# A change to a kernel

A Trainium2 kernel in Tile for eight cores. Each change is traced through the code before it is run; then its result is given, and at the end why.

## The inputs

From the reference program:

~~~python
D_MODEL = 1024
BATCH = 1
SEQ = 512
DEPTH = 2
GRID_W = 64
CTX_LEN = 256
N_MIXERS = 3
N_A_LAYERS = (DEPTH + 2) // N_MIXERS
N_B_LAYERS = (DEPTH + 1) // N_MIXERS
N_C_LAYERS = DEPTH // N_MIXERS
BLOCK = 128
WINDOW = 128
BAND = BLOCK + 2 * WINDOW
A_HEAD_DIM = 64
A_HEADS = D_MODEL // A_HEAD_DIM
A_KV_HEADS = A_HEADS // 4
A_GROUP = A_HEADS // A_KV_HEADS
A_Q_DIM = A_HEADS * A_HEAD_DIM
A_KV_DIM = A_KV_HEADS * A_HEAD_DIM
A_QKV_DIM = A_Q_DIM + 2 * A_KV_DIM
CHUNK = 128
B_WIDTH = D_MODEL
B_GROUPS = 8
B_GROUP_W = B_WIDTH // B_GROUPS
C_HEAD_DIM = 128
C_HEADS = D_MODEL // C_HEAD_DIM
C_KV_HEADS = C_HEADS // 2
C_GROUP = C_HEADS // C_KV_HEADS
C_Q_DIM = C_HEADS * C_HEAD_DIM
C_KV_DIM = C_KV_HEADS * C_HEAD_DIM
C_QKV_DIM = C_Q_DIM + 2 * C_KV_DIM
FFN_HIDDEN = int(math.ceil(8 * D_MODEL / 3 / 256)) * 256
ROPE_THETA = 10000.0
RMS_EPS = 1e-6
LN_EPS = 1e-5
NEG_INF = -1e30
kernel_name = 'hybrid_interleaved_dit_prefix_ctx'
_drawn_inputs = setup_float32
def setup_float32(seed: int = 0) -> dict:
    key = jax.random.key(0)
    ks = jax.random.split(key, 24)
    def nrm(k, shape, scale):
        return jax.random.normal(k, shape, jnp.float32) * scale
    d = D_MODEL
    return {
        'x': nrm(ks[0], (BATCH, SEQ, d), 1.0),
        'c': nrm(ks[1], (BATCH, d), 1.0),
        'ctx': nrm(ks[2], (BATCH, CTX_LEN, d), 1.0),
        'c_ctx': nrm(ks[3], (d,), 1.0),
        'ada_w': nrm(ks[4], (DEPTH, d, 6 * d), 0.5 * d ** -0.5),
        'ada_b': nrm(ks[5], (DEPTH, 6 * d), 0.01),
        'norm_g': 1.0 + nrm(ks[6], (DEPTH, 4, d), 0.01),
        'ffn_w_in': nrm(ks[7], (DEPTH, d, 2 * FFN_HIDDEN), d ** -0.5),
        'ffn_w_out': nrm(ks[8], (DEPTH, FFN_HIDDEN, d), FFN_HIDDEN ** -0.5),
        'a_w_qkv': nrm(ks[9], (N_A_LAYERS, d, A_QKV_DIM), d ** -0.5),
        'a_w_o': nrm(ks[10], (N_A_LAYERS, A_Q_DIM, d), A_Q_DIM ** -0.5),
        'a_sink': nrm(ks[11], (N_A_LAYERS, A_HEADS), 0.5),
        'b_w_in': nrm(ks[12], (N_B_LAYERS, d, 2 * B_WIDTH), d ** -0.5),
        'b_b_in': nrm(ks[13], (N_B_LAYERS, 2 * B_WIDTH), 0.01),
        'b_ln_g': 1.0 + nrm(ks[14], (N_B_LAYERS, B_WIDTH), 0.01),
        'b_ln_b': nrm(ks[15], (N_B_LAYERS, B_WIDTH), 0.01),
        'b_w_s': nrm(ks[16], (N_B_LAYERS, B_GROUPS, CHUNK, CHUNK), CHUNK ** -0.5),
        'b_b_s': 1.0 + nrm(ks[17], (N_B_LAYERS, B_GROUPS, CHUNK), 0.02),
        'b_w_o': nrm(ks[18], (N_B_LAYERS, B_WIDTH, d), B_WIDTH ** -0.5),
        'c_w_qkv': nrm(ks[19], (N_C_LAYERS, d, C_QKV_DIM), d ** -0.5),
        'c_w_o': nrm(ks[20], (N_C_LAYERS, C_Q_DIM, d), C_Q_DIM ** -0.5),
        'c_q_g': 1.0 + nrm(ks[21], (N_C_LAYERS, C_HEAD_DIM), 0.01),
        'c_k_g': 1.0 + nrm(ks[22], (N_C_LAYERS, C_HEAD_DIM), 0.01),
    }
def setup_float32(seed=0):
    import zlib
    import numpy as np
    out = dict(_drawn_inputs(seed))
    spreads = {}
    factors = {'norm_g': 6.111,
     'a_sink': 8.0,
     'b_b_in': 44.381,
     'b_ln_g': 64.0,
     'b_ln_b': 64.0,
     'b_b_s': 55.801}
    for name, (base, spread) in spreads.items():
        noise = np.random.default_rng([zlib.crc32(name.encode()), seed]).standard_normal(out[name].shape)
        drawn = base * np.exp(spread * noise) if base else spread * noise
        out[name] = jnp.asarray(drawn.astype(out[name].dtype))
    for name, factor in factors.items():
        out[name] = (out[name] * factor).astype(out[name].dtype)
    return out
def setup_inputs():
    return {k: jnp.asarray(v).astype(jnp.bfloat16) for k, v in setup_float32(0).items()}
~~~

## The kernel

This version passes the check below. Parts that the changes do not touch are left out, as marked.

~~~python
import numpy as np
import ml_dtypes
import concourse.bass as bass
from concourse import mybir
BF = mybir.dt.bfloat16
F32 = mybir.dt.float32
AF = mybir.ActivationFunctionType
ALU = mybir.AluOpType
AX = mybir.AxisListType
GROUPS = [list(range(8))]
A8 = ("core_a", "core_b", "hbm")
D = 1024
NT = 32
FH = 2816
FS = FH // 8
MT = [(0, 128), (128, 128), (256, 96)]
def input_shard_spec():
    return {
        "ada_w": (None, A8, None),
        "c": (None, A8),
        "c_ctx": (A8,),
        "ffn_w_out": (None, A8, None),
        "b_ln_g": (None, A8),
        "b_ln_b": (None, A8),
        "b_w_s": (None, A8, None, None),
        "b_b_s": (None, A8, None),
    }
def _consts():
# ... lines 29 to 32 left out
    cos = np.tile(np.cos(ang).T, (4, 1))
    sin = np.tile(np.sin(ang).T, (4, 1))
    ident = np.eye(128)
# ... lines 36 to 43 left out
    mask_l = np.where(kj >= qi, 0.0, -1e30)
    mask_r = np.where(kj <= qi, 0.0, -1e30)
    sel = np.zeros((128, 512))
# ... lines 47 to 49 left out
    hot = np.zeros((128, 16))
# ... lines 51 to 55 left out
class Merge:
    def __init__(self, bufs):
        self.bufs = bufs
        self.taken = {t: [] for t in bufs}
        self.freed = set()
        self.free = {}
        self.done = {}
        self.warm = None
    def run(self, streams, lag=None):
        lag = lag or [0.0] * len(streams)
        heads = [[next(s, None), s] for s in streams]
        while any(h[0] is not None for h in heads):
            best = None
            for i, (a, _) in enumerate(heads):
# ... lines 70 to 84 left out
                score = st + (lag[i] * dur if dur >= 0.4 else 0.0)
                if best is None or score < best[0] - 1e-9:
                    best = (score, st, i)
            assert best is not None, [h[0] for h in heads]
            _, st, i = best
            eng, dur, needs, key, delay, takes, frees = heads[i][0]
            for t, k in takes:
                self.taken[t].append(k)
            self.freed.update(frees)
            if eng == "PE" and self.warm is not None and st - self.free.get(eng, st) > 0.8:
                self.warm(self, min(int((st - self.free[eng]) * 0.7 / 0.22), 16))
            self.free[eng] = st + dur
            if eng == "Pool" and delay >= 2.0:
                go = max(st + dur + 0.4, self.free.get("DMA", 0.0))
                self.free["DMA"] = go + 1.46
                self.done[key] = go + 1.46 + 0.35
            elif key is not None:
                self.done[key] = st + dur + delay
            heads[i][0] = next(heads[i][1], None)
def step(eng, dur, needs=(), key=None, delay=0.1, takes=(), frees=()):
    return (eng, dur, tuple(needs), key, delay, tuple(takes), tuple(frees))
def kernel(tc, ins, outs):
    ET = mybir.EngineType
    with tc.manual_schedule(engines={ET.PE, ET.DVE, ET.Activation, ET.Pool, ET.SP}):
        _kernel(tc, ins, outs)
def _kernel(tc, ins, outs):
# ... lines 111 to 115 left out
    NCST = cst_np.shape[1]
    I32 = mybir.dt.int32
    loads = []
    M = {}
    def after(i, j):
        tc.add_manual_dep(i.ins, j.ins.name, mybir.DependencyInfo(
            mybir.DependencyClass.Sync, mybir.DependencyReason.DATA), reason="pace")
    def load(dst, src, window=2, gate=None):
        i = nc.sync.dma_start(out=dst, in_=src)
        if gate is not None:
            after(i, gate)
        if len(loads) >= window:
            after(i, loads[-window])
        loads.append(i)
        return i
    with tc.sbuf_pool(name="wts", bufs=1) as P, tc.sbuf_pool(name="work", bufs=1) as W:
        hab = [P.tile([128, 8, 256], BF, name=f"hab{s}") for s in range(2)]
        frb = [P.tile([128, 8, 256], BF, name=f"frb{s}") for s in range(2)]
        mga = P.tile([128, 8, 32], F32, name="mga")
        mgb = P.tile([128, 8, 32], F32, name="mgb")
        mg1 = P.tile([128, 8, 48], F32, name="mg1")
        oa = [P.tile([128, 8, NT], BF, name=f"oa{h}") for h in range(2)]
        ga = [P.tile([128, 8, NT], BF, name=f"ga{h}") for h in range(2)]
        sgs = [P.tile([128, 8, 4], F32, name=f"sgs{h}") for h in range(2)]
        shared = hab + frb + [mga, mgb, mg1] + oa + ga + sgs
        cc_cm = tc.collective(replica_groups=GROUPS, shared_outs=[t[:] for t in shared], sems=21)
        cc = cc_cm.__enter__()
        sem_it = iter(cc.sems)
        def send(out_ap, in_ap, rearrange=None, repeat=None):
            s = next(sem_it)
            kw = dict(rearrange=rearrange) if rearrange else dict(repeat=repeat)
            inc = cc.remote_dma_broadcast_einops(out_ap, in_ap, remote_sem=s, **kw)
            cc.wait_inc(s, inc, acquire=[out_ap])
        early = tc.sbuf_pool(name="early", bufs=1)
        E = early.__enter__()
        cols = P.tile([128, 4], BF, name="cols")
        cst = P.tile([128, NCST], BF, name="cst")
        prm = E.tile([128, 2, 128], BF, name="prm")
        sinkc = P.tile([128, 8], BF, name="sinkc")
        nc.scalar.dma_start(out=cols[:, 0:1], in_=ins["c"].rearrange("b (p o) -> (b p) o", o=1))
        nc.scalar.dma_start(out=cols[:, 1:2], in_=ins["c_ctx"].rearrange("(p o) -> p o", o=1))
        def ada_load(i, q, **kw):
            t = P.tile([128, 2048], BF, name=f"ada{i}{q}", tag="ada", bufs=3)
            load(t[:], ins["ada_w"][i, :, 2048 * q:2048 * q + 2048], **kw)
            return t
        a0 = [ada_load(0, 0, window=99), None, None]
        nc.scalar.dma_start(out=cst[:], in_=cst_d[:, :])
        ident = cst[:, 0:128]
        mask_l = cst[:, 128:256]
        mask_r = cst[:, 256:384]
        sel = cst[:, 384:896]
        hot = cst[:, 896:912]
        xin = [E.tile([128, D], BF, name=f"xin{j}") for j in range(6)]
        xsrc = [ins["x"][0, 128 * j:128 * j + 128, :] for j in range(4)] + \
            [ins["ctx"][0, 128 * j:128 * j + 128, :] for j in range(2)]
        wqkv = E.tile([128, 8, 320], BF, name="wqkv")
# ... lines 172 to 183 left out
        tab = E.tile([128, 1152], F32, name="tab")
# ... lines 185 to 189 left out
        xs = E.tile([64, D], BF, name="xs")
# ... lines 191 to 194 left out
        wo = P.tile([128, 8, D], BF, name="wo")
        wov = ins["a_w_o"][0].rearrange("(k p) n -> p k n", p=128)
        rows = P.tile([128, 3, 128], BF, name="rows")
        ws = P.tile([128, 128], BF, name="ws")
        wb = P.tile([128, 8, 2, 128], BF, name="wb")
        wis, wfs, wf2s = [], [], []
        def load_ffn(i, pool, **kw):
            wis.append(pool.tile([128, 8, 2, FS], BF, name=f"wi{i}"))
            wfs.append(pool.tile([128, 2, D], BF, name=f"wf{i}"))
            wf2s.append(pool.tile([96, D], BF, name=f"wf2{i}"))
            v = ins["ffn_w_in"][i].rearrange("(k p) (j n) -> p k j n", p=128, j=2)
            for q in range(4):
                for j in range(2):
                    load(wis[i][:, 2 * q:2 * q + 2, j], v[:, 2 * q:2 * q + 2, j, bass.ds(pid * FS, FS)], **kw)
                    kw = {}
            load(wfs[i][:], ins["ffn_w_out"][i, 0:256].rearrange("(k p) n -> p k n", p=128))
            load(wf2s[i][:], ins["ffn_w_out"][i, 256:352])
        for q in range(4):
            load(wo[:, 2 * q:2 * q + 2], wov[:, 2 * q:2 * q + 2])
        load_ffn(0, P)
        junk = P.tile([128, 512], BF, name="junk")
        nc.vector.memset(junk[:], 0.0)
        ones = P.tile([128, 128], BF, name="ones")
        nc.vector.memset(ones[:], 1.0)
        onesf = P.tile([128, 128], F32, name="onesf")
        nc.vector.memset(onesf[:], 1.0)
        onesd = P.tile([128, 128], BF, name="onesd")
        nc.vector.memset(onesd[:], 1.0 / D)
        epsf = P.tile([128, NT], F32, name="epsf")
        nc.vector.memset(epsf[:], 1e-6 / 128)
        dummy = P.tile([128, 1], F32, name="dummy")
        mTs = [P.tile([128, 128], BF, name=f"mT{h}") for h in range(2)]
        ess = [P.tile([128, 128], BF, name=f"es{h}") for h in range(2)]
        mns = [P.tile([128, 68], BF, name=f"mn{h}") for h in range(2)]
# ... lines 229 to 232 left out
        def rsqrt(src, n, tag, need, key, scale=None, eps=None, frees=()):
            if scale is not None:
                yield step("DVE", 0.09, need, key + "a", 0.12, frees=frees)
                a = W.tile([128, n], F32, name=tag + "a")
# ... lines 237 to 239 left out
            y = W.tile([128, n], F32, name=tag + "y")
            nc.vector.tensor_scalar(y[:].bitcast(I32), src.bitcast(I32), -0.5, 1597463007.0, op0=ALU.mult, op1=ALU.add)
            yield step("DVE", 0.09, (key + "y",), key + "t", 0.12)
            t = W.tile([128, n], F32, name=tag + "t")
            nc.vector.tensor_mul(t[:], y[:], y[:])
            yield step("DVE", 0.09, (key + "t",), key + "w", 0.12, frees=frees)
            w = W.tile([128, n], F32, name=tag + "w")
            nc.vector.scalar_tensor_tensor(w[:], t[:], RA, src, op0=ALU.mult, op1=ALU.mult)
            q, nm = w, "w"
            for i, (c, m) in enumerate(((R2, w), (R1, w), (R0, y))):
                kk = key if i == 2 else f"{key}q{i}"
                yield step("DVE", 0.09, (key + nm,), kk, 0.12)
                z = W.tile([128, n], F32, name=f"{tag}z{i}")
# ... lines 253 to 255 left out
        def bc_t(r):
            return r.unsqueeze(1).broadcast_to([128, 8, r.shape[1]])
        def bc_d(m, n=NT):
            return m.unsqueeze(2).broadcast_to([128, m.shape[1], n])
        PSB = {"big": 4, "sm": 1, "den": 1, "p0": 1, "p1": 1}
        ps_cm = tc.psum_pool(name="ps", bufs=1)
        PS = ps_cm.__enter__()
        def big(shape, dt=F32):
            return PS.tile(shape, dt, name="big", bufs=PSB["big"])
        def small(shape, dt=F32):
            return PS.tile(shape, dt, name="sm", tag="sm", bufs=1)
        nc.scalar.activation(dummy[:], ones[:, 0:1], AF.Tanh)
        th = P.tile([128, 2], F32, name="th")
        nc.scalar.activation(th[:], cols[:, 0:2], AF.Tanh, scale=0.5)
        sc2 = P.tile([128, 2], F32, name="sc2")
        nc.vector.scalar_tensor_tensor(sc2[:], th[:], 1.0, cols[:, 0:2], op0=ALU.add, op1=ALU.mult)
        silu2 = P.tile([128, 2], BF, name="silu2")
        nc.vector.tensor_scalar(silu2[:], sc2[:], 0.5, None, op0=ALU.mult)
        mp = PS.tile([128, 112], F32, name="mp", tag="den")
        def mod_mms(a, c0, n):
            for j in range(16):
                i = nc.tensor.matmul(mp[:, c0 + n * j:c0 + n * j + n], a[:, 128 * j:128 * j + 128], silu2[:, 0:n],
                                     start=True, stop=True)
            return i
        jk = PS.tile([128, 512], F32, name="jk", tag="p1")
        def keep_warm(n):
            for _ in range(n):
                nc.tensor.matmul(jk[:], junk[:, 0:128], junk[:], start=True, stop=True)
        keep_warm(9)
        mod_mms(a0[0], 0, 2)
        ms_a = P.tile([128, 32], F32, name="ms_a")
        nc.scalar.copy(ms_a[:], mp[:, 0:32])
        send(mga[:], ms_a[:], repeat="R p c -> S p R c")
        xTa = E.tile([128, 8, 768], BF, name="xTa")
        ssq = P.tile([128, 6], F32, name="ssq")
        sqj = E.tile([128, D], BF, name="sqj")
        pc = P.tile([128, 160], F32, name="pc")
        adab = lambda i, j0, j1: pc[:, 48 * i + j0:48 * i + j1]
        ng = lambda i, n: pc[:, 96 + 32 * i + 8 * n:96 + 32 * i + 8 * n + 8]
        rt = P.tile([128, 6], F32, name="rt")
        R = E.tile([128, 768], F32, name="R")
        md0 = P.tile([128, 16, 2], F32, name="md0")
        s_x = P.tile([128, 8, 2], F32, name="s_x")
        wf_ = E.tile([128, 8, 192], F32, name="wf_")
        whi = E.tile([128, 8, 320], BF, name="whi")
        wlo = E.tile([128, 8, 256], BF, name="wlo")
        cf_ = E.tile([128, 8, 64], F32, name="cf_")
        chi = E.tile([128, 8, 192], BF, name="chi")
        clo = E.tile([128, 8, 128], BF, name="clo")
        shc = E.tile([128, 8, 2, 2], BF, name="shc")
        shb = E.tile([128, 2, 8, 128], BF, name="shb")
        bps = P.tile([128, 6], F32, name="bps")
        bq = P.tile([128, 3], F32, name="bq")
        bq8 = P.tile([128, 1], F32, name="bq8")
        v_sb = P.tile([128, 6, 64], BF, name="v_sb")
        kc = P.tile([128, 2, 256], BF, name="kc")
        qr = P.tile([128, 2, 512], BF, name="qr")
        kr = P.tile([128, 2, 512], BF, name="kr")
        def gathered(tag, mg, w):
            mr = P.tile([128, w], F32, name="mr" + tag)
            nc.vector.tensor_reduce(mr[:], mg[:].rearrange("p r c -> p c r"), axis=AX.X, op=ALU.add)
            return mr
        def scale_of(tag, g, sc):
            t = P.tile([128, 8], F32, name=tag)
            nc.vector.scalar_tensor_tensor(t[:], sc, 1.0, g, op0=ALU.add, op1=ALU.mult)
            return t
        def gate_of(tag, g, gv):
            t = P.tile([128, 8], F32, name=tag)
            nc.vector.tensor_mul(t[:], g, gv)
            return t
        def token_tile(j):
            K = f"tr{j}"
# ... lines 328 to 340 left out
        def squares():
            for j in range(6):
                yield step("ACT", 1.05, (f"x{j}",), f"sq{j}", 0.15)
                nc.scalar.activation(sqj[:], xin[j][:], AF.Square, accum_out=ssq[:, j:j + 1])
        def params():
            yield step("PE", 0.25, ("prm",), "pp", 0.15, [("sm", "pp")])
            pp = small([128, 160], BF)
            nc.tensor.transpose(pp[:, 0:96], prm[0:96, 0, :], ident[0:96, 0:96])
            nc.tensor.transpose(pp[:, 96:160], prm[0:64, 1, :], ident[0:64, 0:64])
            yield step("ACT", 0.2, ("pp",), "pc", 0.15, frees=["pp"])
            nc.scalar.copy(pc[:], pp[:])
        def token_scales(j0, n):
            K = f"rt{j0}"
# ... lines 354 to 356 left out
            KR = f"R{j0}"
            yield step("DVE", 0.2 * n, (K,), KR + "d", 0.15)
            dg = E.tile([128, 4, 128], F32, name="dg")
# ... lines 360 to 412 left out
        def project(ps, whl, c0, t0, n, p_):
            for k in range(8):
                i = nc.tensor.matmul(ps, whl[p_][:, k, c0:c0 + 128], xTa[:, k, t0:t0 + n],
                                     start=k == 0 and p_ == 0, stop=k == 7 and p_ == 1)
            return i
        PSQ = {}
        def projections():
            xl4 = tuple(f"xT{j}" for j in range(4))
            yield step("PE", 2.1, xl4 + ("whk", "whk2"), "kp0", 0.1)
            PSQ["k"] = PS.tile([128, 512], F32, name="kp", tag="p0")
# ... lines 423 to 436 left out
            PSQ["q"] = PS.tile([128, 512], F32, name="qp", tag="p1")
# ... lines 438 to 444 left out
        def split(dst, src, K, need):
            yield step("ACT", 0.32, (need,), K + "h", 0.15)
            nc.scalar.copy(dst[0], src)
            yield step("DVE", 0.35, (K + "h",), K, 0.15)
            nc.vector.tensor_sub(dst[1], src, dst[0])
        def scaled(nm, s, ps, Rs, need, bias, scale, frees=()):
            t0 = E.tile([128, 256], F32, name=f"rope0{nm}{s}")
            yield step("DVE", 0.35, need, f"{nm}{s}t0", 0.15, frees=frees)
            nc.vector.tensor_mul(t0[:], ps, Rs)
            yield step("ACT", 0.4, (f"{nm}{s}t0", "bq"), f"{nm}{s}f", 0.15)
            f = t0
            nc.scalar.activation(f[:], t0[:], AF.Identity, bias=bias, scale=scale)
            return f
        def rope(nm, dst, s, scale, bias):
            c = slice(256 * s, 256 * s + 256)
            K = f"{nm}{s}"
# ... lines 461 to 466 left out
            t1 = E.tile([128, 256], F32, name=f"ropea{nm}{s}")
            nc.gpsimd.tensor_mul(t1[:], f[:], cosT[:, c])
            yield step("DVE", 0.35, (K + "rp",), K + "t2", 0.15, frees=[K + "rp"])
            t2 = E.tile([128, 256], F32, name=f"ropeb{nm}{s}")
# ... lines 471 to 475 left out
        def kcs():
            yield step("DVE", 0, ("kcp", "R4"))
            f = yield from scaled("c", 0, PSQ["c"][:], R[:, 512:768], ("kcp",), bq[:, 2:3], 1.0, frees=["kcp"])
            yield from split((kc[:, 0, :], kc[:, 1, :]), f[:], "kc", "c0f")
        def values():
# ... lines 481 to 491 left out
            vb = E.tile([128, 2, 64], F32, name="vb")
            nc.scalar.copy(vb[:], vp[:, 6:8, :])
            yield step("DVE", 0.45, ("vp", "rt4", "vb"), "vr", 0.15, frees=["vp"])
            vr = E.tile([128, 6, 64], F32, name="vr")
# ... lines 496 to 501 left out
        xT = P.tile([128, 2, 8, NT], BF, name="xT")
        sk4 = P.tile([1, 4], BF, name="sk4")
        sk_b = P.tile([128, 4], F32, name="sk_b")
        sk_c = P.tile([4, 1], F32, name="sk_c")
# ... lines 506 to 522 left out
        def layer0_gates():
# ... lines 524 to 530 left out
            ms_b = P.tile([128, 32], F32, name="ms_b")
# ... lines 532 to 536 left out
            md0b = P.tile([128, 32], F32, name="md0b")
# ... lines 538 to 542 left out
        def loader():
# ... lines 544 to 550 left out
            load(rows[0:1, 0, :], ins["b_b_in"][0:1, bass.ds(pid * 128 + 1024, 128)], 4)
            load(rows[0:1, 1, :], ins["b_ln_b"][:, :], 4)
            load(rows[0:1, 2, :], ins["b_b_s"][0], 4)
            load(ws[:], ins["b_w_s"][0, 0], 4)
            early.__exit__(None, None, None)
            late = tc.sbuf_pool(name="late", bufs=1, reuse_waits="tile")
            L = late.__enter__()
            wbo = L.tile([128, 8, D], BF, name="wbo")
            wbov = ins["b_w_o"][0].rearrange("(k p) n -> p k n", p=128)
            for q in range(4):
                load(wbo[:, 2 * q:2 * q + 2], wbov[:, 2 * q:2 * q + 2])
            load_ffn(1, L)
            wbos.append(wbo)
            acts.extend(L.tile([128, 3, 256], BF, name=f"act{h}") for h in range(2))
            fps.extend(L.tile([128, 8, 8, NT], BF, name=f"fp{h}") for h in range(2))
            pools.append(late)
        a1, wbos, pools, acts, fps = [], [], [], [], []
        PASS = ((0, 0), (0, 1), (1, 0))
        oT = P.tile([128, 512], BF, name="oT")
        def attention(h):
            H = f"h{h}"
            mx = P.tile([128, 4, 2], F32, name=f"mx{h}")
            sneed = ("k0", "k1", f"q{h}") + (("h0c",) if h else ())
            for bi in range(2):
# ... lines 575 to 577 left out
                K = f"{H}s{bi}"
# ... lines 579 to 594 left out
            K = H + "c"
# ... lines 596 to 609 left out
            mm = P.tile([128, 4], F32, name=f"mm{h}")
            nc.vector.tensor_max(mm[:], mx[:, :, 0], mx[:, :, 1])
            mn = mns[h]
            m2 = P.tile([128, 4], F32, name=f"m2{h}")
# ... lines 614 to 616 left out
            yield step("PE", 0.1, (H + "mn",), H + "sm", 0.1, [("sm", H + "sm")])
            sm = small([68, 128], BF)
            nc.tensor.transpose(sm[:], mn[:], ident)
            mT = mTs[h]
            yield step("DVE", 0.15, (H + "sm",), H + "mT", 0.1, frees=[H + "sm"])
            nc.vector.tensor_copy(mT[0:68, :], sm[:])
            es = ess[h]
            yield step("ACT", 0.25, (H + "mT",), H + "es", 0.1)
            nc.scalar.activation(es[0:4, :], mT[0:4, :], AF.Exp, bias=sk_c[:])
            op = den = None
            first = True
            for bi in range(2):
                b = 2 * h + bi
                lo, hi = max(0, b - 1), min(4, b + 2)
                tiles = list(range(lo, hi)) + [4, 5]
                nt = len(tiles)
                pTs = [W.tile([128, 5, 128], BF, name=f"pT{h}{hd}", bufs=2) for hd in range(2)]
                keys = []
                for g0 in range(0, nt, 4):
                    grp = tiles[g0:g0 + 4]
                    K = f"{H}t{bi}{g0}"
                    yield step("PE", 0.27 * len(grp), (H + "mT",), K, 0.1, [("big", K + "0"), ("big", K + "1")])
                    sts = [big([128, 512]) for hd in range(2)]
                    for i, g in enumerate(grp):
                        masked = g < 4 and g != b
                        for j, (x, y) in enumerate(PASS + ((2, 2),)):
                            for hd in range(2):
                                r = slice(64 * hd, 64 * hd + 64)
                                u = 2 * bi + hd
                                o = sts[hd][:, 128 * i:128 * i + 128]
                                if j == 3:
                                    kk, qv = sel[r, 128 * u:128 * u + 128], mT[r, :]
                                else:
                                    qv = qr[r, x, 128 * b:128 * b + 128]
                                    kk = kr[r, y, 128 * g:128 * g + 128] if g < 4 else \
                                        kc[r, y, 128 * (g - 4):128 * (g - 4) + 128]
                                nc.tensor.matmul(o, kk, qv, start=j == 0, stop=j == 3 and not masked)
                        if masked:
                            for hd in range(2):
                                nc.tensor.matmul(sts[hd][:, 128 * i:128 * i + 128], mask_l if g < b else mask_r,
                                                 ident, start=False, stop=True)
                    for hd in range(2):
                        yield step("ACT", 0.15 + 0.085 * len(grp), (K,), f"{K}e{hd}", 0.1, frees=[K + str(hd)])
                        nc.scalar.activation(
                            pTs[hd][:, g0:g0 + len(grp), :].rearrange("p a b -> p (a b)"),
                            sts[hd][:, 0:128 * len(grp)], AF.Exp)
                        keys.append(f"{K}e{hd}")
                if first:
                    yield step("PE", 0.1, (H + "es", "k0t0", "k1t0", "q0t0", "q1t0", "v"), H + "d0", 0.0, [(f"p{h}", H + "op"), ("den", H + "den")])
                    op = PS.tile([128, 256], F32, name=f"p{h}", tag=f"p{h}")
                    den = PS.tile([4, 128], F32, name="den", tag="den")
                    nc.tensor.matmul(den[:], ident[:, 0:4], es[:], start=True, stop=False)
                    first = False
                for hd in range(2):
                    r = slice(64 * hd, 64 * hd + 64)
                    u = 2 * bi + hd
                    yield step("PE", 0.11 * nt, keys, f"{H}pv{u}", 0.1)
                    for i, g in enumerate(tiles):
                        nc.tensor.matmul(op[r, 128 * bi:128 * bi + 128], v_sb[:, g, :], pTs[hd][:, i, :],
                                         start=i == 0, stop=i == nt - 1)
                    for i, g in enumerate(tiles):
                        nc.tensor.matmul(den[:], hot[:, 4 * u:4 * u + 4], pTs[hd][:, i, :],
                                         start=False, stop=u == 3 and i == nt - 1)
            yield step("DVE", 0.9, (f"{H}pv3",), H + "rd", 0.1, frees=[H + "den"])
            rd = P.tile([4, 128], BF, name=f"rd{h}")
            with nc.allow_low_precision("softmax normalizer"):
                nc.vector.reciprocal(rd[:], den[:])
            yield step("PE", 0.3, (H + "rd",), H + "rb", 0.1, [("sm", H + "rb")])
            rb = small([128, 256])
            for bi in range(2):
                for hd in range(2):
                    r = slice(64 * hd, 64 * hd + 64)
                    u = 2 * bi + hd
                    nc.tensor.matmul(rb[r, 128 * bi:128 * bi + 128], sel[0:4, 128 * u:128 * u + 64], rd[:],
                                     start=True, stop=True)
            rbs = W.tile([128, 256], F32, name=f"rbs{h}", tag=f"yg{h}")
            yield step("ACT", 0.3, (H + "rb",), H + "rbs", 0.1, frees=[H + "rb"])
            nc.scalar.copy(rbs[:], rb[:])
            yield step("DVE", 0.35, (H + "rbs",), H + "oT", 0.1, frees=[H + "op"])
            nc.vector.tensor_mul(oT[:, 256 * h:256 * h + 256], op[:], rbs[:])
            yield step("Pool", 0.3, (H + "oT",), H + "oa", 1.0)
            send(oa[h][:], oT[:, 256 * h:256 * h + 256].rearrange("p (s t) -> p s t", s=8),
                 rearrange="R p S c -> S p R c")
        def layer1_constants():
            for q in range(3):
                yield step("PE", 1.0, ("late", "loads"), f"m1{q}", 0.1, [("big", "m1")] if q == 0 else ())
                if q == 0:
                    mp1 = big([128, 48])
# ... lines 705 to 708 left out
            n1 = P.tile([128, 48], F32, name="ms1")
# ... lines 710 to 714 left out
            md = P.tile([128, 48], F32, name="md1")
# ... lines 716 to 726 left out
            wsT = P.tile([128, 128], BF, name="wsT")
# ... lines 728 to 732 left out
            lbb = P.tile([128, 128], BF, name="lbb")
# ... lines 734 to 739 left out
            bt = P.tile([128, 128], F32, name="bt")
            nc.scalar.copy(bt[:], btp[:])
            fcol = P.tile([128, 2], F32, name="fcol")
            nc.scalar.copy(fcol[:], cols[:, 2:4])
            M["wsT"], M["bt"], M["fcol"] = wsT, bt, fcol
        hbs = [P.tile([128, 8, NT], BF, name=f"hb{h}") for h in range(2)]
        def rest(h):
            H = f"h{h}"
            yh = None
            def wt(name, shape=(128, 8, NT), dt=F32):
                return W.tile(list(shape), dt, name=f"{name}{h}")
            def proj(w, src, need, T):
                for d2 in range(2):
                    yield step("PE", 0.9, need, H + T + f"y{d2}", 0.1, [(f"p{h}", H + T)] if d2 == 0 else ())
                    if d2 == 0:
                        y = PS.tile([128, 8, NT], F32, name=f"p{h}", tag=f"p{h}")
                    for d in range(4 * d2, 4 * d2 + 4):
                        for k in range(8):
                            nc.tensor.matmul(y[:, d, :], w[:, k, 128 * d:128 * d + 128], src[:, k, :],
                                             start=k == 0, stop=k == 7)
                return y
            def sumsq(src, need, T):
                yield step("ACT", 0.3, need, H + T + "q", 0.15)
                s = wt("sqs", dt=BF)
                nc.scalar.activation(s[:], src, AF.Square)
                yield step("PE", 0.35, (H + T + "q",), H + T + "st", 0.15, [("sm", H + T + "st")])
                st = small([128, NT])
                nc.tensor.matmul(st[:], onesf[:], epsf[:], start=True, stop=False)
                for k in range(8):
                    nc.tensor.matmul(st[:], onesd[:], s[:, k, :], start=False, stop=k == 7)
                r = yield from rsqrt(st[:], NT, f"rs{h}", (H + T + "st",), H + T + "r", frees=[H + T + "st"])
                return r
            def residual(y, ykey, xprev, gm, T, buf, out=None):
                yield step("DVE", 0.34, (ykey, "md0"), H + T + "g", 0.12)
                yg = wt("yg")
                nc.vector.tensor_mul(yg[:], y[:], bc_d(gm))
                r = yield from sumsq(y[:], (ykey,), T)
                yield step("DVE", 0.34, (H + T + "r",), H + T + "yr", 0.12, frees=[buf])
                nc.vector.tensor_mul(yg[:], yg[:], bc_t(r[:]))
                yield step("DVE", 0.34, (H + T + "yr",), H + T + "x", 0.12)
                xn_ = out or P.tile([128, 8, NT], F32, name=f"x{T}{h}")
                nc.vector.tensor_add(xn_[:], yg[:], xprev)
                return xn_
            def modulated(x, xkey, s, sh, T, need=(), by_k=False):
                yield step("DVE", 0.34, (xkey,) + need, H + T + "xm", 0.12)
                xm = wt("xm")
                nc.vector.tensor_mul(xm[:], x[:], bc_d(s))
                r = yield from sumsq(x[:], (xkey,), T + "m")
                yield step("DVE", 0.34, (H + T + "mr",), H + T + "xr", 0.12)
                nc.vector.tensor_mul(xm[:], xm[:], bc_t(r[:]))
                hb = hbs[h]
                yield step("DVE", 0.34, (H + T + "xr",), H + T + "hb", 0.12)
                nc.vector.tensor_add(hb[:], xm[:], bc_d(sh))
                yield step("Pool", 0.3, (H + T + "hb",), H + T + "ha", 2.6)
                if by_k:
                    ha = hab[h][:].rearrange("p k (r t) -> p k r t", r=8)
                    send(ha, hb[:], repeat="R p k t -> S p k R t")
                else:
                    send(hab[h][:].rearrange("p k t -> p (k t)").rearrange("p (r c) -> p r c", r=8),
                         hb[:].rearrange("p k t -> p (k t)"), repeat="R p c -> S p R c")
                    ha = hab[h][:].rearrange("p k t -> p (k t)").rearrange("p (r k t) -> p r k t", r=8, k=8)
                return ha
            def ffn(i, ha, key, T):
                act = acts[h]
                wi, wf, wf2 = wis[i], wfs[i], wf2s[i]
                for mi, (m0, mw) in enumerate(MT):
                    K = f"{H}{T}gu{mi}"
# ... lines 807 to 813 left out
                    sg = W.tile([128, 256], BF, name=f"sg{h}", bufs=2)
# ... lines 815 to 818 left out
                for d2 in range(4):
                    K = f"{H}{T}fo{d2}"
# ... lines 821 to 839 left out
                f = PS.tile([128, 8, NT], F32, name=f"p{h}", tag=f"p{h}")
                for r in range(8):
                    nc.tensor.matmul(f[:].rearrange("p d t -> p (d t)"), ident, fr[:, r, :], start=r == 0, stop=r == 7)
                return f
            y = yield from proj(wo, oa[h], (H + "oa",), "a")
            x1 = yield from residual(y, H + "ay1", xT[:, h], M["gm0"], "1", H + "a")
            ha = yield from modulated(x1, H + "1x", M["sf0"], M["sh0"], "1")
            f = yield from ffn(0, ha, H + "1ha", "f0")
            x2 = yield from residual(f, H + "f0f", x1[:], M["gf0"], "2", H + "f0f")
            ha = yield from modulated(x2, H + "2x", M["s1"][:], M["sh1"], "2", ("md1",), by_k=True)
            K = H + "up"
            yield step("PE", 0.9, (H + "2ha",), K, 0.1, [("big", K)])
            up = big([128, 256])
            for k in range(8):
                nc.tensor.matmul(up[:], wb[:, k, 0, :], ha[:, k, :, :], start=k == 0, stop=k == 7)
            KV = H + "vp"
            yield step("PE", 1.1, (H + "2ha",), KV, 0.1, [("big", KV)])
            vps = big([128, 2, 128])
            for c in range(2):
                for k in range(8):
                    nc.tensor.matmul(vps[:, c, :], ha[:, k, 4 * c:4 * c + 4, :].rearrange("p r t -> p (r t)"), wb[:, k, 1, :],
                                     start=k == 0, stop=False)
                nc.tensor.matmul(vps[:, c, :], ones[:], rows[:, 0, :], start=False, stop=True)
            v = wt("v", (128, 2, 128))
            ss = P.tile([128, 2, 2], F32, name=f"ss{h}")
            vs = W.tile([128, 2, 128], F32, name=f"vs{h}", tag=f"xm{h}")
# ... lines 866 to 899 left out
            mt = W.tile([128, 2, 128], F32, name=f"mt{h}", tag=f"yg{h}")
            nc.vector.scalar_tensor_tensor(mt[:], mxp[:], fcol[:, 1:2], bt[:].unsqueeze(1).broadcast_to([128, 2, 128]),
                                           op0=ALU.mult, op1=ALU.add)
            gt = P.tile([128, 256], BF, name=f"gt{h}")
# ... lines 904 to 915 left out
            for c in range(2):
                K = f"{H}tp{c}"
# ... lines 918 to 930 left out
        def half(h):
            yield from attention(h)
            yield from rest(h)
        mg = Merge(PSB)
        mg.done.update(x0=4.6, x1=5.5, x2=6.3, prm=7.3, x3=7.9, wk=9.0, wq=10.4, wv=11.2, x4=12.0, x5=12.8, tab=14.5,
                       mga=8.4, ada=18.0, late=42.0)
        mg.free.update(PE=5.6, ACT=6.0, DVE=5.2, Pool=6.5)
        jb = []
        def warm(m, n):
            if len(m.taken["den"]) < 2 or not all(k in m.freed for k in m.taken["den"]):
                return
            if not jb:
                jb.append(PS.tile([128, 512], F32, name="jk1", tag="den"))
            for _ in range(n):
                nc.tensor.matmul(jb[0][:], junk[:, 0:128], junk[:], start=True, stop=True)
        mg.warm = warm
        front = [weights(), params(), token_scales(0, 4), projections()] + \
            [rope("k", kr, s, 1.0, bq[:, 0:1]) for s in range(2)] + [rope("q", qr, 0, 0.125, bq8[:])] + \
            [token_tile(j) for j in range(4)] + \
            [squares(), weights_pool(), kcs(), token_scales(4, 2), token_tile(4), token_tile(5), half(0),
# ... lines 951 to 957 left out
~~~

## The check

Each version is built for the chip and then run in the instruction-level simulator with its race detector on. The run must end, and the outputs must be finite and agree with the reference within bounds. A version can fail by a data race, a semaphore race, a deadlock, NaN or inf, wrong values, a read of memory that it has not written, or a refusal by the build. The simulator fills memory that was never written with NaN and refuses most reads of bytes that still belong to an earlier tile. Tile gives a tile its slot at its first write; tiles of one tag take their slots in the order in which the code first writes them, while other ready work may be reordered; a deadlock over slots is found when the kernel is built.

## Change 1, to the kernel above

~~~diff
--- before.py
+++ after.py
@@ -91,7 +91,7 @@
             for t, k in takes:
                 self.taken[t].append(k)
             self.freed.update(frees)
-            if eng == "PE" and self.warm is not None and st - self.free.get(eng, st) > 0.8:
+            if eng == "PE" and self.warm is not None and st - self.free.get(eng, st) > 0.6:
                 self.warm(self, min(int((st - self.free[eng]) * 0.7 / 0.22), 16))
             self.free[eng] = st + dur
             if eng == "Pool" and delay >= 2.0:
@@ -209,8 +209,8 @@
                     kw = {}
             load(wfs[i][:], ins["ffn_w_out"][i, 0:256].rearrange("(k p) n -> p k n", p=128))
             load(wf2s[i][:], ins["ffn_w_out"][i, 256:352])
-        for q in range(4):
-            load(wo[:, 2 * q:2 * q + 2], wov[:, 2 * q:2 * q + 2])
+        for q in range(8):
+            load(wo[:, q], wov[:, q])
         load_ffn(0, P)
         junk = P.tile([128, 512], BF, name="junk")
         nc.vector.memset(junk[:], 0.0)
@@ -557,8 +557,8 @@
             L = late.__enter__()
             wbo = L.tile([128, 8, D], BF, name="wbo")
             wbov = ins["b_w_o"][0].rearrange("(k p) n -> p k n", p=128)
-            for q in range(4):
-                load(wbo[:, 2 * q:2 * q + 2], wbov[:, 2 * q:2 * q + 2])
+            for q in range(8):
+                load(wbo[:, q], wbov[:, q])
             load_ffn(1, L)
             wbos.append(wbo)
             acts.extend(L.tile([128, 3, 256], BF, name=f"act{h}") for h in range(2))
@@ -623,77 +623,76 @@
             es = ess[h]
             yield step("ACT", 0.25, (H + "mT",), H + "es", 0.1)
             nc.scalar.activation(es[0:4, :], mT[0:4, :], AF.Exp, bias=sk_c[:])
-            op = den = None
-            first = True
+            tiles_, pT_, keys_ = {}, {}, {0: [], 1: []}
             for bi in range(2):
                 b = 2 * h + bi
-                lo, hi = max(0, b - 1), min(4, b + 2)
-                tiles = list(range(lo, hi)) + [4, 5]
-                nt = len(tiles)
-                pTs = [W.tile([128, 5, 128], BF, name=f"pT{h}{hd}", bufs=2) for hd in range(2)]
-                keys = []
-                for g0 in range(0, nt, 4):
-                    grp = tiles[g0:g0 + 4]
-                    K = f"{H}t{bi}{g0}"
-                    yield step("PE", 0.27 * len(grp), (H + "mT",), K, 0.1, [("big", K + "0"), ("big", K + "1")])
-                    sts = [big([128, 512]) for hd in range(2)]
-                    for i, g in enumerate(grp):
-                        masked = g < 4 and g != b
-                        for j, (x, y) in enumerate(PASS + ((2, 2),)):
-                            for hd in range(2):
-                                r = slice(64 * hd, 64 * hd + 64)
-                                u = 2 * bi + hd
-                                o = sts[hd][:, 128 * i:128 * i + 128]
-                                if j == 3:
-                                    kk, qv = sel[r, 128 * u:128 * u + 128], mT[r, :]
-                                else:
-                                    qv = qr[r, x, 128 * b:128 * b + 128]
-                                    kk = kr[r, y, 128 * g:128 * g + 128] if g < 4 else \
-                                        kc[r, y, 128 * (g - 4):128 * (g - 4) + 128]
-                                nc.tensor.matmul(o, kk, qv, start=j == 0, stop=j == 3 and not masked)
-                        if masked:
-                            for hd in range(2):
-                                nc.tensor.matmul(sts[hd][:, 128 * i:128 * i + 128], mask_l if g < b else mask_r,
-                                                 ident, start=False, stop=True)
+                tiles_[bi] = list(range(max(0, b - 1), min(4, b + 2))) + [4, 5]
+                pT_[bi] = [W.tile([128, 5, 128], BF, name=f"pT{h}{hd}", bufs=2) for hd in range(2)]
+            def scores_t(bi, g0):
+                b = 2 * h + bi
+                grp = tiles_[bi][g0:g0 + 4]
+                K = f"{H}t{bi}{g0}"
+                yield step("PE", 0.3 * len(grp), (H + "mT",), K, 0.1, [("big", K + "0"), ("big", K + "1")])
+                sts = [big([128, 512]) for hd in range(2)]
+                for i, g in enumerate(grp):
+                    masked = g < 4 and g != b
+                    for j, (x, y) in enumerate(PASS + ((2, 2),)):
+                        for hd in range(2):
+                            r = slice(64 * hd, 64 * hd + 64)
+                            u = 2 * bi + hd
+                            o = sts[hd][:, 128 * i:128 * i + 128]
+                            if j == 3:
+                                kk, qv = sel[r, 128 * u:128 * u + 128], mT[r, :]
+                            else:
+                                qv = qr[r, x, 128 * b:128 * b + 128]
+                                kk = kr[r, y, 128 * g:128 * g + 128] if g < 4 else \
+                                    kc[r, y, 128 * (g - 4):128 * (g - 4) + 128]
+                            nc.tensor.matmul(o, kk, qv, start=j == 0, stop=j == 3 and not masked)
+                    if masked:
+                        for hd in range(2):
+                            nc.tensor.matmul(sts[hd][:, 128 * i:128 * i + 128], mask_l if g < b else mask_r,
+                                             ident, start=False, stop=True)
+                for hd in range(2):
+                    yield step("ACT", 0.15 + 0.085 * len(grp), (K,), f"{K}e{hd}", 0.15, frees=[K + str(hd)])
+                    nc.scalar.activation(
+                        pT_[bi][hd][:, g0:g0 + len(grp), :].rearrange("p a b -> p (a b)"),
+                        sts[hd][:, 0:128 * len(grp)], AF.Exp)
+                    keys_[bi].append(f"{K}e{hd}")
+            def weighted(bi):
+                n = len(tiles_[bi])
+                yield step("PE", 0.15 * n, keys_[bi], f"{H}pv{bi}", 0.15)
+                cs = slice(128 * bi, 128 * bi + 128)
+                for i, g in enumerate(tiles_[bi]):
                     for hd in range(2):
-                        yield step("ACT", 0.15 + 0.085 * len(grp), (K,), f"{K}e{hd}", 0.1, frees=[K + str(hd)])
-                        nc.scalar.activation(
-                            pTs[hd][:, g0:g0 + len(grp), :].rearrange("p a b -> p (a b)"),
-                            sts[hd][:, 0:128 * len(grp)], AF.Exp)
-                        keys.append(f"{K}e{hd}")
-                if first:
-                    yield step("PE", 0.1, (H + "es", "k0t0", "k1t0", "q0t0", "q1t0", "v"), H + "d0", 0.0, [(f"p{h}", H + "op"), ("den", H + "den")])
-                    op = PS.tile([128, 256], F32, name=f"p{h}", tag=f"p{h}")
-                    den = PS.tile([4, 128], F32, name="den", tag="den")
-                    nc.tensor.matmul(den[:], ident[:, 0:4], es[:], start=True, stop=False)
-                    first = False
-                for hd in range(2):
-                    r = slice(64 * hd, 64 * hd + 64)
-                    u = 2 * bi + hd
-                    yield step("PE", 0.11 * nt, keys, f"{H}pv{u}", 0.1)
-                    for i, g in enumerate(tiles):
-                        nc.tensor.matmul(op[r, 128 * bi:128 * bi + 128], v_sb[:, g, :], pTs[hd][:, i, :],
-                                         start=i == 0, stop=i == nt - 1)
-                    for i, g in enumerate(tiles):
-                        nc.tensor.matmul(den[:], hot[:, 4 * u:4 * u + 4], pTs[hd][:, i, :],
-                                         start=False, stop=u == 3 and i == nt - 1)
-            yield step("DVE", 0.9, (f"{H}pv3",), H + "rd", 0.1, frees=[H + "den"])
-            rd = P.tile([4, 128], BF, name=f"rd{h}")
-            with nc.allow_low_precision("softmax normalizer"):
-                nc.vector.reciprocal(rd[:], den[:])
-            yield step("PE", 0.3, (H + "rd",), H + "rb", 0.1, [("sm", H + "rb")])
-            rb = small([128, 256])
-            for bi in range(2):
-                for hd in range(2):
-                    r = slice(64 * hd, 64 * hd + 64)
-                    u = 2 * bi + hd
-                    nc.tensor.matmul(rb[r, 128 * bi:128 * bi + 128], sel[0:4, 128 * u:128 * u + 64], rd[:],
-                                     start=True, stop=True)
+                        r = slice(64 * hd, 64 * hd + 64)
+                        nc.tensor.matmul(op[r, cs], v_sb[:, g, :], pT_[bi][hd][:, i, :], start=i == 0, stop=i == n - 1)
+                for i, g in enumerate(tiles_[bi]):
+                    for hd in range(2):
+                        r = slice(64 * hd, 64 * hd + 64)
+                        if i == 0:
+                            u = 2 * bi + hd
+                            nc.tensor.matmul(den[r, cs], sel[:, 128 * u:128 * u + 64], es[:], start=True, stop=False)
+                        nc.tensor.matmul(den[r, cs], ones[:, 0:64], pT_[bi][hd][:, i, :], start=False, stop=i == n - 1)
+            yield from scores_t(0, 0)
+            yield from scores_t(1, 0)
+            yield step("PE", 0.0, (H + "es", "k0t0", "k1t0", "q0t0", "q1t0", "v"), H + "d0", 0.0,
+                       [(f"p{h}", H + "op"), ("den", H + "den")])
+            op = PS.tile([128, 256], F32, name=f"p{h}", tag=f"p{h}")
+            den = PS.tile([128, 256], F32, name="den", tag="den")
+            if len(tiles_[0]) > 4:
+                yield from scores_t(0, 4)
+            yield from weighted(0)
+            if len(tiles_[1]) > 4:
+                yield from scores_t(1, 4)
+            yield from weighted(1)
             rbs = W.tile([128, 256], F32, name=f"rbs{h}", tag=f"yg{h}")
-            yield step("ACT", 0.3, (H + "rb",), H + "rbs", 0.1, frees=[H + "rb"])
-            nc.scalar.copy(rbs[:], rb[:])
-            yield step("DVE", 0.35, (H + "rbs",), H + "oT", 0.1, frees=[H + "op"])
-            nc.vector.tensor_mul(oT[:, 256 * h:256 * h + 256], op[:], rbs[:])
+            yield step("ACT", 0.3, (f"{H}pv1",), H + "rbs", 0.15, frees=[H + "den"])
+            nc.scalar.copy(rbs[:], den[:])
+            ops = W.tile([128, 256], F32, name=f"ops{h}", tag=f"xm{h}")
+            yield step("DVE", 0.35, (f"{H}pv1",), H + "ops", 0.15, frees=[H + "op"])
+            nc.vector.tensor_copy(ops[:], op[:])
+            yield step("Pool", 0.7, (H + "rbs", H + "ops"), H + "oT", 0.15)
+            nc.gpsimd.tensor_tensor(oT[:, 256 * h:256 * h + 256], ops[:], rbs[:], op=ALU.divide)
             yield step("Pool", 0.3, (H + "oT",), H + "oa", 1.0)
             send(oa[h][:], oT[:, 256 * h:256 * h + 256].rearrange("p (s t) -> p s t", s=8),
                  rearrange="R p S c -> S p R c")
@@ -848,13 +847,13 @@
             x2 = yield from residual(f, H + "f0f", x1[:], M["gf0"], "2", H + "f0f")
             ha = yield from modulated(x2, H + "2x", M["s1"][:], M["sh1"], "2", ("md1",), by_k=True)
             K = H + "up"
-            yield step("PE", 0.9, (H + "2ha",), K, 0.1, [("big", K)])
+            KV = H + "vp"
+            yield step("PE", 1.0, (H + "2ha",), K, 0.1, [("big", K), ("big", KV)])
             up = big([128, 256])
+            vps = big([128, 2, 128])
             for k in range(8):
                 nc.tensor.matmul(up[:], wb[:, k, 0, :], ha[:, k, :, :], start=k == 0, stop=k == 7)
-            KV = H + "vp"
-            yield step("PE", 1.1, (H + "2ha",), KV, 0.1, [("big", KV)])
-            vps = big([128, 2, 128])
+            yield step("PE", 1.2, (H + "2ha",), KV, 0.1)
             for c in range(2):
                 for k in range(8):
                     nc.tensor.matmul(vps[:, c, :], ha[:, k, 4 * c:4 * c + 4, :].rearrange("p r t -> p (r t)"), wb[:, k, 1, :],
@@ -935,12 +934,15 @@
         mg.done.update(x0=4.6, x1=5.5, x2=6.3, prm=7.3, x3=7.9, wk=9.0, wq=10.4, wv=11.2, x4=12.0, x5=12.8, tab=14.5,
                        mga=8.4, ada=18.0, late=42.0)
         mg.free.update(PE=5.6, ACT=6.0, DVE=5.2, Pool=6.5)
-        jb = []
+        jb = [None, -1]
         def warm(m, n):
-            if len(m.taken["den"]) < 2 or not all(k in m.freed for k in m.taken["den"]):
+            if not all(k in m.freed for k in m.taken["den"]):
                 return
-            if not jb:
-                jb.append(PS.tile([128, 512], F32, name="jk1", tag="den"))
+            if jb[1] != len(m.taken["den"]):
+                k = f"warm{len(m.taken['den'])}"
+                m.taken["den"].append(k)
+                m.freed.add(k)
+                jb[:] = [PS.tile([128, 512], F32, name="jk1", tag="den"), len(m.taken["den"])]
             for _ in range(n):
                 nc.tensor.matmul(jb[0][:], junk[:, 0:128], junk[:], start=True, stop=True)
         mg.warm = warm
~~~

### Trace

1. Hunks in order.
 - `run`: the idle threshold that calls `self.warm` drops from 0.8 to 0.6.
 - `wo` and `wbo`: eight loads of one `k` plane replace four loads of two.
 - `attention`: both score groups come first. `pT_` is allocated for both blocks. `den` grows from [4,128] to [128,256] F32 in tag "den". The `rb` tile of tag "sm" goes. `rbs` copies `den`, `ops` (tag `xm{h}`) copies `op`, and Pool divides.
 - `rest`: `up` and `vps` of tag "big" are taken in one step.
 - `warm`: the guard `len(m.taken["den"]) < 2` goes, and a new `jk1` tile of tag "den" is made whenever the taken count has changed.

2. Loads. Old q=0 covered planes 0 and 1, and q=3 covered 6 and 7. New q=0, 3 and 7 cover planes 0, 3 and 7, so `wo[:, q]` and `wov[:, q]` are both [128,1024] and every plane is written once. In `load`, `loads[-window]` only paces the queue, and more entries mean more edges to earlier loads. No cycle arises, since every edge points backwards.

3. Block indices and `pT`. For h=0, b=0 gives tiles 0,1,4,5 (four) and b=1 gives 0,1,2,4,5 (five). For h=1, b=2 gives 1,2,3,4,5 and b=3 gives 2,3,4,5. Each `pT{h}{hd}` has two tiles against `bufs=2`, and `scores_t(0,0)` is emitted before `scores_t(1,0)`, so first writes follow slot order. In h=0 the fifth tile of block 1 is written by `scores_t(1, 4)` before `weighted(1)`. In h=1 that of block 0 is written by `scores_t(0, 4)` before `weighted(0)`. The needs `keys_[bi]` are read after those generators finish. All columns read are written.

4. Does the new `den` accumulate correctly in one bank? [128,256] F32 is 1 KiB per partition, so one bank. For hd=0 the output is partitions 0-63, for hd=1 64-127. The Trainium skill's PSUM page says a first matmul clears written-bits over the whole 2 KiB bank, but only on the quadrants it writes. At i=0, hd=0 clears quadrants 0-1, adds its first tile, then hd=1 clears quadrants 2-3. No open group shares a quadrant. `weighted(1)` starts after every matmul of `weighted(0)`, and its start clears bits, not the first block's data. `op` interleaves its heads in the same manner. All 256 columns on 128 partitions are written before `rbs` and `ops` read them.

5. Sink term. `sel[:, 128u:128u+64]` now contracts all 128 rows with `es`. The old `sel[0:4, ...]` by `rd` product shows that row u selects u, and `sel[r, ...]` with r=64:128 implies an entry in row 64+u as well. Rows 64+u of `es` must therefore be zero, not merely finite. Their initialisation lies in left-out lines after `mns`. The old full-height `ident[:, 0:4]` by `es` product shows that those rows were at least finite. Their exact value stays open.

6. Pool divide. `ops` and `rbs` are SBUF F32 and `oT` is SBUF bf16, so GpSimd touches no PSUM, which the Trainium skill's PSUM page forbids it. `rbs` and `ops` borrow `yg{h}` and `xm{h}`, which `rest(h)` uses only after `attention(h)`, so the borrow precedes the later tiles. `den` is nonzero, as it is a sum of exponentials. This closes on `yield step("Pool", 0.7, (H + "rbs", H + "ops"), ...)` plus the tile dependencies.

7. `up` and `vps`. The step counts both slots against the four of "big" before either is written, so the model never admits more than four live tiles. `up` has all its matmuls before the first `vps` write in this stream. Their consumers are partly left out, but the two old reservations were for the same two tiles. No new circular need is visible.

8. Which tiles use "den", and in which order? First `mp = PS.tile([128, 112], F32, name="mp", tag="den")`, with one slot. `mod_mms(a0[0], 0, 2)` writes columns 0-31 and `ms_a` reads them. Only column range 0-31 is served at that point, and `a0 = [ada_load(0, 0, window=99), None, None]` still has two entries to come. `mod_mms` takes an offset and a width and always writes `mp`, while `ms_b` is [128,32] in `layer0_gates`: two sets of 16 columns. That generator is partly left out. Yet the function's parameters, `mp`'s spare columns, `ms_b` and `ada=18.0` point to later writes of `mp` inside the merged schedule. The printed `mp1` is a separate "big" tile for layer 1.

9. Does the tracker know that `mp` holds the slot? `taken` starts as `{t: [] for t in bufs}`, and no printed line before `mg.warm = warm` appends an entry for `mp`. The printed takers are `h0den` and `h1den`, two in all, which is what the old `< 2` test waited for: with a single cached `jb`, that test meant that no later "den" tile would appear. It also kept `warm` away while `mp` was pending.

10. New first trip: `m.taken["den"]` is `[]`, so `all(...)` over nothing is True and the function does not return. `jb[1]` is -1 against 0, so `warm0` is entered as taken and freed, and `jk1` is made in tag "den".

11. Does `warm` get called before the gates? The model begins with PE free at 5.6. Token tiles arrive at 4.6, 5.5, 6.3 and 7.9, and weights at 9.0 and 10.4 before scaling. Projections need `whk` and `whk2`, which go through other engines first, and x4 and x5 arrive at 12.0 and 12.8. A PE gap above 0.6 before 18.0 is very likely. Exact durations are partly left out. A gap of 0.7 gives `int(0.7*0.7/0.22)` = 2 matmuls into `jk1`.

12. What follows? Those `jk1` matmuls stand on the PE queue before the later `mod_mms` matmuls, under `manual_schedule` with PE included. Their first write needs the one "den" slot, which `mp` releases only after all its accessors, the later PE matmuls and the `ms_b` copy included. Those PE matmuls stand behind `jk1`. PE then waits on itself: a slot cycle. Entering `warm0` in `freed` helps only the tracker and releases nothing of `mp`.

13. Could later trips be sound? After h0, taken is `warm0, h0den`, freed at the `rbs` step, whose copy is emitted before the next PE step. A fresh `jk1` follows, then `h1den` gets a fresh turn. The repeated-tile logic is sound there; the opening case is not.

14. Weighing. Attention's arithmetic, banks and shapes close, apart from the unseen zero rows of `es`. The first fault met is the vacuous `all([])`, letting `jk1` claim the single "den" slot while `mp` is still to be written. It rests on an idle gap and on gate lines partly unseen, both strongly implied. The forecast is a deadlock over slots found at the build.

Verdict before the run: it deadlocks (chance of passing: 23 in 100).

### Result

The version was refused by the build.

~~~text
AssertionError: tensor_tensor on nc.gpsimd: divide with in0 dt.float32, in1 dt.float32 and out dt.bfloat16 has no Pool-engine datapath: with a floating-point out the Pool engine runs only pow, or add, subtract and mult on floating-point inputs (neuron-cc: NCC_IBIR766 "the Pool engine only supports pow/add/subtract/mult for float TensorTensor", or NCC_IXCG966 / NCC_IXCG083 when in0 is a 32- or 64-bit integer); use nc.vector.tensor_tensor
~~~

## Why change 1 failed

Another version passed the same check. Against the failing version:

~~~diff
--- before.py
+++ after.py
@@ -673,6 +673,13 @@
                             u = 2 * bi + hd
                             nc.tensor.matmul(den[r, cs], sel[:, 128 * u:128 * u + 64], es[:], start=True, stop=False)
                         nc.tensor.matmul(den[r, cs], ones[:, 0:64], pT_[bi][hd][:, i, :], start=False, stop=i == n - 1)
+            def normalized(bi):
+                cs = slice(128 * bi, 128 * bi + 128)
+                rd = W.tile([128, 128], F32, name=f"rd{h}")
+                yield step("DVE", 0.85, (f"{H}pv{bi}",), f"{H}rd{bi}", 0.12, frees=[H + "den"] if bi else ())
+                nc.vector.reciprocal(rd[:], den[:, cs])
+                yield step("DVE", 0.2, (f"{H}rd{bi}",), H + ("oT" if bi else "o0"), 0.12, frees=[H + "op"] if bi else ())
+                nc.vector.tensor_mul(oT[:, 256 * h + 128 * bi:256 * h + 128 * bi + 128], op[:, cs], rd[:])
             yield from scores_t(0, 0)
             yield from scores_t(1, 0)
             yield step("PE", 0.0, (H + "es", "k0t0", "k1t0", "q0t0", "q1t0", "v"), H + "d0", 0.0,
@@ -682,17 +689,11 @@
             if len(tiles_[0]) > 4:
                 yield from scores_t(0, 4)
             yield from weighted(0)
+            yield from normalized(0)
             if len(tiles_[1]) > 4:
                 yield from scores_t(1, 4)
             yield from weighted(1)
-            rbs = W.tile([128, 256], F32, name=f"rbs{h}", tag=f"yg{h}")
-            yield step("ACT", 0.3, (f"{H}pv1",), H + "rbs", 0.15, frees=[H + "den"])
-            nc.scalar.copy(rbs[:], den[:])
-            ops = W.tile([128, 256], F32, name=f"ops{h}", tag=f"xm{h}")
-            yield step("DVE", 0.35, (f"{H}pv1",), H + "ops", 0.15, frees=[H + "op"])
-            nc.vector.tensor_copy(ops[:], op[:])
-            yield step("Pool", 0.7, (H + "rbs", H + "ops"), H + "oT", 0.15)
-            nc.gpsimd.tensor_tensor(oT[:, 256 * h:256 * h + 256], ops[:], rbs[:], op=ALU.divide)
+            yield from normalized(1)
             yield step("Pool", 0.3, (H + "oT",), H + "oa", 1.0)
             send(oa[h][:], oT[:, 256 * h:256 * h + 256].rearrange("p (s t) -> p s t", s=8),
                  rearrange="R p S c -> S p R c")
~~~

The message names the instruction: a `tensor_tensor` on `nc.gpsimd` doing divide with float32 inputs and a bfloat16 output. Only one printed line matches: `nc.gpsimd.tensor_tensor(oT[:, 256 * h:256 * h + 256], ops[:], rbs[:], op=ALU.divide)`. `ops` and `rbs` are `W.tile([128, 256], F32, ...)`, and `oT` is `P.tile([128, 512], BF, name="oT")`.

The rule comes from the message: with a floating-point output the Pool engine runs only pow, or add, subtract and mult on floating-point inputs. Divide is in neither list, so the builder asserts when the line is traced. Slots, banks and values play no part.

In the repair, the second hunk deletes that line together with the `rbs` and `ops` copies that fed it, and calls `normalized(0)` and `normalized(1)`. The first hunk defines `normalized`: `nc.vector.reciprocal(rd[:], den[:, cs])` and then `nc.vector.tensor_mul(...)` into `oT`. That is a cure, because the quotient is formed by a reciprocal and a multiply on VectorE, which may read PSUM. Each of the two instructions has one PSUM tensor input (`den`, then `op`), within the limit of one that the Trainium skill's PSUM page gives. No Pool arithmetic is left in this normalisation.

On a chip. The build refuses this version, so no program exists and nothing reaches a chip.

The trace in hindsight. Step 6 went wrong. It quoted the step that yields the Pool divide, checked that `ops` and `rbs` lie in SBUF and that `den` is nonzero, and closed. It assumed without checking that Pool has a divide for float operands. The printed line showed the engine and the op, and the printed tiles showed the three dtypes; the operation itself was left untested. The other Pool arithmetic printed in the kernel is `nc.gpsimd.tensor_mul`, so divide was new to that engine in the printed code. Step 14 repeated the error when it said that attention's arithmetic closes.

Steps 8 to 12 forecast a deadlock over tag "den". The version that passed shows no hunk touching `warm`, so it keeps the `all(...)` guard and the per-count `jk1` tile, and it built and ran. Step 11's gap before 18.0 was never counted, and step 8 inferred later writes of `mp` that no printed line shows. Step 9 found no entry for `mp` in `taken`, but only among printed lines. Which of these links fails is not shown.

Step 5's doubt about the rows of `es` is answered for the simulator: the passing version keeps the same matmul.

To carry over. When a change moves arithmetic to `nc.gpsimd`, check that Pool supports that operation for those dtypes, not only that the operands lie in SBUF: by this message a float-output `tensor_tensor` there has no divide.
